# A change to a kernel

A Trainium2 kernel in raw Bass. Each change is traced through the code before it is run; then its result is given, and at the end why.

## The inputs

From the reference program:

~~~python
D_MODEL = 1024
BATCH = 1
SEQ = 256
DEPTH = 2
LRU_WIDTH = D_MODEL // 2
LRU_HEADS = 8
LRU_HEAD_DIM = LRU_WIDTH // LRU_HEADS
CONV_WIDTH = 4
LRU_C = 8.0
RWKV_WIDTH = D_MODEL // 2
RWKV_HEAD_DIM = 64
RWKV_HEADS = RWKV_WIDTH // RWKV_HEAD_DIM
DECAY_LORA = 64
AAA_LORA = 64
GATE_LORA = 128
RWKV_IN = 3 * RWKV_WIDTH + DECAY_LORA + AAA_LORA + GATE_LORA
EVEN_IN = 2 * LRU_WIDTH + RWKV_IN
GN_EPS = 64e-5
DIFF_HEAD_DIM = 64
DIFF_HEADS = D_MODEL // (2 * DIFF_HEAD_DIM)
DIFF_V_DIM = 2 * DIFF_HEAD_DIM
QKV_DIM = 2 * DIFF_HEADS * 2 * DIFF_HEAD_DIM + DIFF_HEADS * DIFF_V_DIM
ROPE_DIM = DIFF_HEAD_DIM // 4
ROPE_THETA = 500000.0
Q_BLOCK = 128
FFN_DIM = 2816
N_EXPERTS = 8
TOP_K = 2
EXPERT_DIM = 3584
RMS_EPS = 1e-6
F32 = jnp.float32
GRID_W = 64
CTX_LEN = 256
QBLK = 128
ROPE_THETA_2 = 10000.0
EPS = 1e-6
POOL_GROUPS = 4
POOL_CH = 64
POOL_DIM = POOL_GROUPS * POOL_CH
POOL_WINDOWS = (2, 4, 8, 16)
HEAD_DIM = 64
GQA_HEADS = 12
GQA_KV_HEADS = 4
MLA_HEADS = 8
MLA_V = 64
def setup_inputs(seed=0):
    out = dict(first_inputs(seed))
    for name, value in second_inputs(seed + 1).items():
        if name != "x":
            out[name + "_2"] = value
    return out
def setup_inputs(seed=0):
    import zlib
    import numpy as np
    out = dict(_drawn_inputs(seed))
    spreads = {}
    factors = {'e_gate_a_b': 8.0,
     'e_gate_x_b': 8.0,
     'e_k_k': 4.963,
     'e_k_a': 2.825,
     'e_gn_w': 3.714,
     'e_gn_b': 3.824,
     'o_k_norm': 3.162,
     'o_lambda_q1': 2.693,
     'o_subln': 3.998,
     'ctx_2': 3.295,
     'l0_ada_b_2': 4.057,
     'l0_norm_mix_2': 5.975,
     'l0_norm_ffn_2': 2.684,
     'l0_pool_scale_2': 5.824,
     'l0_q_gain_2': 8.0,
     'l0_k_gain_2': 8.0,
     'l1_ada_b_2': 4.533,
     'l1_norm_mix_2': 8.0,
     'l1_norm_ffn_2': 2.964,
     'l1_mla_q_a_gain_2': 8.0,
     'l1_mla_kv_a_gain_2': 8.0,
     'l1_mla_w_uq_2': 4.619,
     'l1_mla_q_gain_2': 8.0,
     'l1_mla_k_gain_2': 8.0,
     'l1_na_q_gain_2': 8.0,
     'l1_na_k_gain_2': 8.0,
     'l1_na_rpb_2': 40.765}
    for name, (base, spread) in spreads.items():
        noise = np.random.default_rng([zlib.crc32(name.encode()), seed]).standard_normal(out[name].shape)
        drawn = base * np.exp(spread * noise) if base else spread * noise
        out[name] = jnp.asarray(drawn.astype(out[name].dtype))
    for name, factor in factors.items():
        out[name] = (out[name] * factor).astype(out[name].dtype)
    return out
~~~

## The kernel

This version passes the check below. Parts that the changes do not touch are left out, as marked.

~~~python
import math
import numpy as np
import concourse.bass as bass
from concourse import mybir
from contextlib import ExitStack
P = 128
D = 1024
KD = D // P
T = 256
NT = T // P
F_FFN = 2816
N_EXP = 8
# ... lines 13 to 65 left out
CONSTS = [("ident", 128), ("headones", 128), ("ones", 128), ("mask4", 512), ("level", 6 * 128),
# ... lines 67 to 77 left out
def program(nc, x_in, ctx_in, pos_in, pack_in, const_in, band_in, bias_in, stream_in, out):
# ... lines 79 to 87 left out
    with ctx:
# ... lines 89 to 103 left out
        with nc.sbuf_tensor("arena", [P, ARENA], f32) as arena:
# ... lines 105 to 110 left out
        psum = ctx.enter_context(nc.psum_tensor("psum", [P, 8, 512], f32))
        sems = {}
        def sem(name):
            if name not in sems:
                sems[name] = ctx.enter_context(nc.semaphore(name))
            return sems[name]
# ... lines 117 to 137 left out
        ident = cst("ident")
# ... lines 139 to 252 left out
        def raw_turn_pe(pe):
            for j in range(NT):
                pe.wait_ge(sem("route_x"), j + 1)
                for c in range(KD):
                    ins = pe.transpose(raw_ps(c)[:, j * P:(j + 1) * P], x_tm[:, j, c * P:(c + 1) * P], ident)
# ... lines 258 to 290 left out
        def idle_pe(pe, n, bank=7, cols=512):
            for _ in range(n):
                pe.matmul(psum[:, bank, 0:cols], ident, cst("mask4")[:, 0:cols], start=True, stop=True)
        def norm_pe(pe, k, xn=xn, bank=0):
            pe.wait_ge(sem("norm_xn"), k + 1)
            for c in range(KD):
                for j in range(NT):
                    ins = pe.transpose(psum[:, bank + c // 2, (c % 2) * T + j * P:(c % 2) * T + j * P + P],
                                       xn[:, j, c * P:(c + 1) * P], ident)
# ... lines 300 to 641 left out
        def ada_tr_pe(pe, l):
            pe.wait_ge(sem("ada_rows"), l + 2)
            for c in range(COLS // P):
                ins = pe.transpose(psum[:, 6 + l, c * P:(c + 1) * P], ada_rows[l][:, c * P:(c + 1) * P], ident)
# ... lines 646 to 769 left out
        def head_rows_pe(pe):
            for c in range(4):
                ins = pe.matmul(psum[32 * c:32 * c + 32, 7, 0:P], cst("headones")[:, 0:P:4], ident, start=True, stop=True)
# ... lines 773 to 783 left out
        def cols_dve(dve):
            def S(ins, name="dve_step"):
                step(dve, ins, name)
# ... lines 787 to 800 left out
            for half in range(2):
                hr = slice(64 * half, 64 * half + 64)
                S(dve.tensor_copy(eye_c[hr], ident[hr, hr]))
# ... lines 804 to 822 left out
            def S(ins, name="dve_step"):
                step(dve, ins, name)
# ... lines 825 to 852 left out
            def S(ins, name="pool_step"):
                step(pool, ins, name)
# ... lines 855 to 897 left out
            def S(ins, name="dve_step"):
                step(dve, ins, name)
# ... lines 900 to 974 left out
        def rwkv_in_pe(pe):
# ... lines 976 to 987 left out
            idle_pe(pe, 2)
# ... lines 989 to 996 left out
            idle_pe(pe, 2)
# ... lines 998 to 1008 left out
        def rwkv_pairs_pe(pe, j):
# ... lines 1010 to 1012 left out
            for a in range(4):
                for c in range(4):
                    src = (ps[:, 8 + c, tk], Bm[:, c, tk], Km[:, c, tk], PR[:, c, j, 0, :])[a]
                    ins = pe.transpose(psum[:, a, c * P:(c + 1) * P], src, ident)
# ... lines 1017 to 1078 left out
                            pe.matmul(psum[rows, b, at], XT[rows, 4 * g + h, :], Yb[rows, 4 * g + h, :], start=True, stop=True)
                        ins = pe.matmul(psum[rows, b + 1, at], Yb[rows, 4 * g + h, :], XT[rows, 4 * g + h, :],
                                        start=True, stop=True)
                ins.then_inc(sem("inv_xy"), 1)
            for m in range(N_INV + 2):
                if m < N_INV:
                    products(m)
                if m >= 2:
                    updates(m - 2)
        def rwkv_uw_pe(pe, j):
            pe.wait_ge(sem("inv_x"), 4 + N_INV)
            b = 2 * j
            for h in range(8):
                pb, c = hd(h)
                for cc in range(2):
                    rows = chunk(cc)
                    pe.matmul(psum[pb:pb + 64, (b, 4 + j)[cc], c * CH:(c + 1) * CH], Pt[rows, j, h * 64:h * 64 + 64],
                              XT[rows, 8 * j + h, :], start=True, stop=True)
            for h in range(8):
                for cc in range(2):
                    rows = chunk(cc)
                    ins = pe.matmul(psum[rows, b + 1, yo(h):yo(h) + 64], XT[rows, 8 * j + h, :],
                                    GVb[rows, j, h * 64:h * 64 + 64], start=True, stop=True)
            ins.then_inc(sem("rw_uw"), 1)
        def rwkv_chunk_pe(pe, n):
            j, rows = n // 2, chunk(n % 2)
            pe.wait_ge(sem("rw_uwev"), NT)
            if n:
                pe.wait_ge(sem("seq_m"), n)
            for h in range(8):
                pb, c = hd(h)
                ins = pe.matmul(psum[rows, 4 + h % 2, c * 64:c * 64 + 64], WTb[pb:pb + 64, j, c, rows],
                                Ms[pb:pb + 64, c, :], start=True, stop=True)
            ins.then_inc(sem("seq_y"), 1)
            for h in range(8):
                pb, c = hd(h)
                hs = slice(h * 64, h * 64 + 64)
                pe.matmul(psum[pb:pb + 64, 1, c * 64:c * 64 + 64], Kt[rows, j, hs], Vt[rows, j, hs],
                          start=(c == 0), stop=False)
            if n:
                pe.wait_ge(sem("seq_ev"), n)
            for h in range(8):
                pb, c = hd(h)
                pe.matmul(psum[pb:pb + 64, 2 + h % 2, c * 64:c * 64 + 64], Ms[pb:pb + 64, c, :],
                          PR[pb:pb + 64, c, j, 1, rows], start=True, stop=True)
            pe.wait_ge(sem("seq_yv"), n + 1)
            for h in range(8):
                pb, c = hd(h)
                ins = pe.matmul(psum[pb:pb + 64, 1, c * 64:c * 64 + 64], Bt[rows, j, h * 64:h * 64 + 64],
                                Ysb[rows, yo(h):yo(h) + 64], start=False, stop=(c == 3))
            ins.then_inc(sem("seq_ms"), 1)
            for h in range(8):
                pb, c = hd(h)
                o = psum[pb:pb + 64, 0, c * 64:c * 64 + 64]
                pe.matmul(o, Vt[rows, j, h * 64:h * 64 + 64], Q4[rows, j, h, 3, :], start=True, stop=False)
# ... lines 1134 to 1139 stand in the diff
            for j in range(NT):
                rwkv_gv_pe(pe, j)
            inverse_pe(pe)
            for j in range(NT):
                rwkv_uw_pe(pe, j)
            for n in range(2 * NT):
                rwkv_chunk_pe(pe, n)
                ada_pe(pe, 0, ADA_SPLIT + 2 * n, ADA_SPLIT + 2 * n + 2)
        def rwkv_act(act):
            for j in range(NT):
                act.wait_ge(sem("rw_tm"), j + 1)
                act.wait_ge(sem("pool_out"), 1)
                for a in range(4):
                    ins = act.activation(tm4[a][:, j, :], psum[:, a, :], ACT.Copy)
                ins.then_inc(sem("rw_tmev"), 1)
            for j in range(NT):
                act.wait_ge(sem("rw_gv"), j + 1)
                act.activation(GVb[:, j, :], psum[:, j, :], ACT.Copy).then_inc(sem("rw_gvev"), 1)
            for m in range(N_INV):
                g = m % 4
                act.wait_ge(sem("inv_y"), 4 + m + 1)
                if m >= 4:
                    act.wait_ge(sem("inv_xy"), m - 3)
                act.activation(Yb[:, 4 * g:4 * g + 4, :], psum[:, m % 2, 0:256].rearrange("p (h t) -> p h t", h=4),
                               ACT.Copy).then_inc(sem("inv_yc"), 1)
            for j in range(NT):
                act.wait_ge(sem("rw_uw"), j + 1)
                for cc in range(2):
                    act.activation(WTb[:, j, :, chunk(cc)],
                                   psum[:, (2 * j, 4 + j)[cc], 0:256].rearrange("p (c t) -> p c t", c=4), ACT.Copy)
                act.activation(Ub[:, j, :], psum[:, 2 * j + 1, :], ACT.Copy).then_inc(sem("rw_uwev"), 1)
        def inverse_dve(dve):
            def S(ins, name="dve_step"):
                step(dve, ins, name)
            def level(l, g):
                j, hs = g // 2, slice(4 * (g % 2), 4 * (g % 2) + 4)
                lv = level_c[:, l, :].unsqueeze(1).to_broadcast([P, 4, CH])
                S(dve.tensor_tensor(AbT[:, 4 * g:4 * g + 4, :], Q4[:, j, hs, 0, :], lv, MUL), "inv_a")
            def four(b):
                return psum[:, b, 0:256].rearrange("p (h t) -> p h t", h=4)
            eye = eye_c.unsqueeze(1).to_broadcast([P, 4, CH])
            for g in range(4):
                gs = slice(4 * g, 4 * g + 4)
                level(0, g)
                S(dve.tensor_tensor(XT[:, gs, :], eye, AbT[:, gs, :], SUB))
            for g in range(4):
                gs = slice(4 * g, 4 * g + 4)
                dve.wait_ge(sem("inv_y"), g + 1)
                S(dve.tensor_tensor(X[:, gs, :], eye, four(g % 2), SUB), "inv_x")
                level(1, g)
            for m in range(N_INV):
                l, g = 1 + m // 4, m % 4
                gs = slice(4 * g, 4 * g + 4)
                if l < 5:
                    dve.wait_ge(sem("inv_y"), 4 + m + 1)
# ... lines 1195 to 1201 left out
            def S(ins, name="dve_step"):
                step(dve, ins, name)
# ... lines 1204 to 1263 left out
            def S(ins, name="dve_step"):
                step(dve, ins, name)
# ... lines 1266 to 1317 left out
            at = 0
            for s, w in enumerate(f["widths"]):
                for i in next_pieces(f, s):
                    piece_act(act, f, i)
                slot_used(act, f["n0"] + s)
                b, tiles = 4 * ((s + f["turn"]) % 2), f["tiles"][s]
                if s == 0:
                    act.wait_ge(sem("norm_xn"), 3)
                for j in range(tiles):
                    ins = act.activation(dst[:, j, at:at + w], psum[:, b + j, 0:w], ACT.Copy, scale=rstd_x[:, j:j + 1])
                ins.then_inc(sem(f["tag"] + "_ev"), 1)
                at += w
                for n in after.get(s, ()):
                    root_act(act, n)
        def split_proj_pe(pe, f):
            for s, w in enumerate(f["widths"]):
                if s >= 2:
                    pe.wait_ge(sem(f["tag"] + "_ev"), s - 1)
                for half in range(2):
                    if s == 0:
                        pe.wait_ge(sem("px_lo"), half + 1)
                    i = 2 * s + half
                    b = i % f["n"]
                    pe.wait_ge(sem("piece_lo"), f["piece0"] + i + 1)
                    for j in range(f["tiles"][s]):
                        dst = psum[:, 4 * ((s + f["turn"]) % 2) + j, 0:w]
                        for k in range(KD // 2):
                            hi, lo = f["hi"][:, b, k * w:(k + 1) * w], f["lo"][:, (b + 2) % f["n"], k * w:(k + 1) * w]
                            xh, xl = f["x"](half * (KD // 2) + k, j)
                            pe.matmul(dst, xh, hi, start=(i % 2 == 0 and k == 0), stop=False)
                            pe.matmul(dst, xh, lo, start=False, stop=False)
                            ins = pe.matmul(dst, xl, hi, start=False, stop=(half == 1 and k == KD // 2 - 1))
                    ins.then_inc(w_used[(f["n0"] + s) % RING] if half else sem("piece_mm"), 1)
        hn_ss = sm("hn_ss", 64)
        def head_norm_dve(dve, v, sq, groups, width, gain):
            ssq = hn_ss[:, 0:groups]
            step(dve, dve.tensor_tensor(sq, v, v, MUL), "dve_step")
            step(dve, dve.tensor_reduce(ssq, sq, AX.X, ADD), "dve_step")
            rstd = inverse_root_dve(dve, ssq, width)
            step(dve, dve.tensor_tensor(v, v, rstd.unsqueeze(2).to_broadcast([P, groups, width]), MUL), "dve_step")
            if gain is not None:
                step(dve, dve.tensor_tensor(v, v, gain.unsqueeze(1).to_broadcast([P, groups, width]), MUL), "dve_step")
        def rope_dve(dve, x1, x2, cos, sin, tmp, shape):
            a, b = tmp
            step(dve, dve.tensor_tensor(a, x1, sin, MUL), "dve_step")
            step(dve, dve.tensor_tensor(b, x2, sin, MUL), "dve_step")
            step(dve, dve.tensor_tensor(x1, x1, cos, MUL), "dve_step")
            step(dve, dve.tensor_tensor(x2, x2, cos, MUL), "dve_step")
            step(dve, dve.tensor_tensor(x1, x1, b, SUB), "dve_step")
            step(dve, dve.tensor_tensor(x2, x2, a, ADD), "dve_step")
        qkv = ar(6144, 6144, "p (j n) -> p j n", j=NT)
        dQT = ar(12288, 2048, "p (c t) -> p c t", c=8)
        dKT = ar(14336, 2048, "p (c t) -> p c t", c=8)
        dP = ar(16384, 1024, "p (u i k) -> p u i k", u=2, i=2)
        dA = ar(17408, 512, "p (u k) -> p u k", u=2)
        dAT = ar(17920, 512, "p (u b q) -> p u b q", u=2, b=2)
# ... lines 1374 to 1379 stand in the diff
        rp_a, rp_k, rp_r = sm("rp_a", 16), sm("rp_k", 16), sm("rp_r", 16)
        posf = sm("posf", 2)
        lam2, nlam = sm("lam2", 2), sm("nlam", 1)
        subg, subc = sm("subg", 128), sm("subc", 1)
        d_mx, d_rs, d_rc = sm("d_mx", 4), sm("d_rs", 4), sm("d_rc", 4)
        junk = sm("junk", 64)
        ADA_1 = 13
        N_QKV = QKV // COLS
        qkv_split = split_proj("qkv", "qkv", [COLS] * N_QKV, [NT] * N_QKV, 4, 12288, 18432,
                               lambda k, j: [x[:, k, j * P:(j + 1) * P] for x in (x_hi, x_lo)], E_PIECES, NB_FFN,
                               mm0=len(E_STEPS))
        dsq0 = ar(24576, 1024)
        o_split = split_out("o_out", hT, 10240, 17408, 6144, 8192, E_PIECES + 2 * N_QKV)
        def diff_cols_dve(dve):
            def S(ins, name="dve_step"):
                step(dve, ins, name)
            S(dve.tensor_copy(posf, pos_i[:, :]))
            for j in range(NT):
                S(dve.tensor_scalar(rp_a[:, 8 * j:8 * j + 8], cst("freq"), posf[:, j:j + 1], None, MUL))
            magic = 1.5 * 2.0 ** 23
            S(dve.tensor_scalar(rp_k, rp_a, 1.0 / (2.0 * math.pi), magic, MUL, ADD))
            S(dve.tensor_scalar(rp_k, rp_k, -magic, None, ADD))
            c1 = 6.28125
            c2 = float(np.float32(2.0 * math.pi - c1))
            c3 = 2.0 * math.pi - c1 - c2
            S(dve.scalar_tensor_tensor(rp_r, rp_k, -c1, rp_a, MUL, ADD))
            S(dve.scalar_tensor_tensor(rp_r, rp_k, -c2, rp_r, MUL, ADD))
            S(dve.scalar_tensor_tensor(rp_r, rp_k, -c3, rp_r, MUL, ADD))
            S(dve.tensor_scalar(rp_r, rp_r, 3.1415925, -3.1415925, MIN, MAX))
            S(dve.tensor_scalar(rp_a, rp_r, -1.0, None, MUL))
            S(dve.tensor_tensor(rp_a, rp_a, rp_r, MAX))
            S(dve.tensor_scalar(rp_a, rp_a, -1.0, math.pi / 2, MUL, ADD))
            for n, (a, b) in enumerate((("o_lambda_q1", "o_lambda_k1"), ("o_lambda_q2", "o_lambda_k2"))):
                S(dve.tensor_tensor_reduce(junk, mat(a), mat(b), 1.0, 0.0, MUL, ADD, lam2[:, n:n + 1]),
                  "df_cols" if n else "dve_step")
            S(dve.tensor_scalar(subg, mat("o_subln"), 1.0 - LAMBDA_INIT, None, MUL))
            route_tables_dve(dve)
            dve.wait_ge(sem("df_sin"), 1)
            S(dve.tensor_tensor(nlam, lam2[:, 1:2], lam2[:, 0:1], SUB))
            S(dve.tensor_scalar(nlam, nlam, -LAMBDA_INIT, None, ADD))
        def diff_cols_act(act):
            act.wait_ge(sem("df_cols"), 1)
            act.activation(rope_s, rp_r, ACT.Sin)
            act.activation(rope_c, rp_a, ACT.Sin)
            act.activation(lam2, lam2, ACT.Exp).then_inc(sem("df_sin"), 1)
        def diff_dve(dve):
            def S(ins, name="dve_step"):
                step(dve, ins, name)
            first_pieces_dve(dve, qkv_split, 1, 2)
            raw_root_dve(dve)
            first_pieces_dve(dve, qkv_split, 2, qkv_split["n"])
            diff_cols_dve(dve)
            ada_z_dve(dve, 1)
            for s in range(N_QKV):
                for i in next_pieces(qkv_split, s):
                    piece_dve(dve, qkv_split, i)
                if s in (2, 3, 5, 6):
                    part, j = s // 4, (s + 1) % 3 % 2
                    name = ("o_q_norm", "o_k_norm")[part]
                    dve.wait_ge(sem("qkv_ev"), s + 1)
                    v = qkv[:, j, part * D:(part + 1) * D].rearrange("p (g d) -> p g d", g=16)
                    head_norm_dve(dve, v, dsq0.rearrange("p (g d) -> p g d", g=16), 16, 64, mat(name))
                    cos, sin = [t[:, 8 * j:8 * j + 8].unsqueeze(1).to_broadcast([P, 16, 8]) for t in (rope_c, rope_s)]
                    tmp = [dsq0[:, 128 * i:128 * i + 128].rearrange("p (g d) -> p g d", g=16) for i in range(2)]
                    rope_dve(dve, v[:, :, 0:8], v[:, :, 8:16], cos, sin, tmp, None)
# ... lines 1445 to 1453 stand in the diff
                S(dve.tensor_reduce(d_mx[:, b:b + 2], psum[:, b:b + 2, 0:w], AX.X, MAX))
                S(dve.tensor_scalar(d_mx[:, b:b + 2], d_mx[:, b:b + 2], -0.125, None, MUL), "df_max")
            def difference(n):
                u, b, w = n % 2, 2 * (n % 2), P * (D_UNITS[n][0] + 1)
                dve.wait_ge(sem("df_exp"), n + 1)
                if n >= 2:
                    dve.wait_ge(sem("df_t"), n - 1)
                S(dve.reciprocal(d_rc[:, b:b + 2], d_rs[:, b:b + 2]))
                S(dve.tensor_scalar(d_rc[:, b + 1:b + 2], d_rc[:, b + 1:b + 2], nlam[:, 0:1], None, MUL))
                S(dve.tensor_scalar(dP[:, u, 1, 0:w], dP[:, u, 1, 0:w], d_rc[:, b + 1:b + 2], None, MUL))
                S(dve.scalar_tensor_tensor(dA[:, u, 0:w], dP[:, u, 0, 0:w], d_rc[:, b:b + 1], dP[:, u, 1, 0:w], MUL, ADD),
                  "df_attn")
            for n in range(N_DU + 1):
                if n < N_DU:
# ... lines 1468 to 1473 stand in the diff
                v = dO[:, j, :].rearrange("p (g d) -> p g d", g=8)
                S(dve.tensor_tensor(v, v, rstd[:, 8 * j:8 * j + 8].unsqueeze(2).to_broadcast([P, 8, P]), MUL), "df_on")
            dve.wait_ge(sem("mix_tr"), 1)
            S(dve.tensor_scalar(hT[:, 4:8, 0:T], psum[:, 2:4, :].rearrange("p b (c t) -> p (b c) t", c=2), subc, None, MUL),
              "mix_fm")
            out_split_dve(dve, o_split, lambda: ada_mods_dve(dve, 1))
        def diff_act(act):
            first_pieces_act(act, qkv_split, 0, 3)
            raw_hi_act(act, 2, lambda c: vec("o_ln_mix", c), x_hi)
            first_pieces_act(act, qkv_split, 3, qkv_split["n"])
            raw_squares_act(act)
            diff_cols_act(act)
            split_proj_act(act, qkv_split, qkv, {s: [16] for s in (2, 3, 5, 6)})
            act.wait_ge(sem("heads_tr"), 1)
            act.activation(dQT, psum[:, 0:4, :].rearrange("p b (c t) -> p (b c) t", c=2), ACT.Copy)\
               .then_inc(sem("q_fm"), 1)
            act.wait_ge(sem("heads_tr"), 2)
            act.activation(dKT[:, 4:8, :], psum[:, 6:8, :].rearrange("p b (c t) -> p (b c) t", c=2), ACT.Copy)\
               .then_inc(sem("q_fm"), 1)
            def exps(n):
                u, b, w = n % 2, 2 * (n % 2), P * (D_UNITS[n][0] + 1)
                act.wait_ge(sem("df_max"), n + 1)
                if n >= 2:
                    act.wait_ge(sem("df_attn"), n - 1)
                for i in range(2):
                    ins = act.activation(dP[:, u, i, 0:w], psum[:, b + i, 0:w], ACT.Exp, bias=d_mx[:, b + i:b + i + 1],
                                         scale=0.125, accum_out=d_rs[:, b + i:b + i + 1])
                ins.then_inc(sem("df_exp"), 1)
            def turned(n):
                u, nb = n % 2, D_UNITS[n][0] + 1
                act.wait_ge(sem("df_t"), n + 1)
                if n >= 2:
                    act.wait_ge(sem("df_pv"), n - 1)
                act.activation(dAT[:, u, 0:nb, :], psum[:, 4 + u, 0:nb * P].rearrange("p (b q) -> p b q", q=P), ACT.Copy)\
                   .then_inc(sem("df_tev"), 1)
            def out(n):
                j, h = D_UNITS[n]
                src = psum[:, 4 + n % 2, 2 * P:3 * P]
                act.wait_ge(sem("df_pv"), n + 1)
                act.activation(dsq[:, n, :], src, ACT.Square, accum_out=hn_ss[:, 8 * j + h:8 * j + h + 1])
                act.activation(dO[:, j, h * P:(h + 1) * P], src, ACT.Copy).then_inc(sem("df_o"), 1)
            for n in range(N_DU + 2):
                if n < N_DU:
                    exps(n)
                if n == N_DU:
                    act.activation(junk[:, 0:2], cst("freq")[:, 0:2], ACT.Sqrt)
                if 0 <= n - 1 < N_DU:
                    turned(n - 1)
                if 0 <= n - 2 < N_DU:
                    out(n - 2)
            root_act(act, 16)
            ada_rows_act(act, 1)
            act.wait_ge(sem("mix_tr"), 1)
            act.activation(hT[:, 0:4, 0:T], psum[:, 0:2, :].rearrange("p b (c t) -> p (b c) t", c=2), ACT.Copy, scale=subc)\
               .then_inc(sem("mix_fm_act"), 1)
            act.wait_ge(sem("mix_fm_act"), 1)
            out_split_act(act, o_split, ("mix_fm", 2))
        def diff_pe(pe):
            split_proj_pe(pe, qkv_split)
            for part in range(2):
                pe.wait_ge(sem("df_rope"), part + 1)
                pe.wait_ge(sem("qkv_ev"), N_QKV - 1 + part)
                for c in range(8):
                    for j in range(NT):
                        at = (c % 2) * T + j * P
# ... lines 1539 to 1550 stand in the diff
                    pb = 64 * i
                    pe.matmul(psum[:, b + i, 0:w], dQT[pb:pb + 64, h, j * P:(j + 1) * P], dKT[pb:pb + 64, h, 0:w],
                              start=True, stop=False)
                for i in range(2):
                    ins = pe.matmul(psum[:, b + i, w - P:w], ident, cst("causal"), start=False, stop=True)
                ins.then_inc(sem("df_s"), 1)
            def turn(n):
                (j, h), u = D_UNITS[n], n % 2
                if n >= 2:
                    pe.wait_ge(sem("df_o"), n - 1)
                pe.wait_ge(sem("df_attn"), n + 1)
                for b in range(j + 1):
                    ins = pe.transpose(psum[:, 4 + u, b * P:(b + 1) * P], dA[:, u, b * P:(b + 1) * P], ident)
                ins.then_inc(sem("df_t"), 1)
            def values(n):
                (j, h), u = D_UNITS[n], n % 2
                pe.wait_ge(sem("df_tev"), n + 1)
                for b in range(j + 1):
                    ins = pe.matmul(psum[:, 4 + u, 2 * P:3 * P], dAT[:, u, b, :],
                                    qkv[:, b, 2 * D + h * P:2 * D + (h + 1) * P], start=(b == 0), stop=(b == j))
                ins.then_inc(sem("df_pv"), 1)
# ... lines 1572 to 1579 stand in the diff
                    turn(n - 2)
                if 0 <= n - 3 < N_DU:
                    values(n - 3)
            ada_pe(pe, 1, ADA_1, ADA_SLOTS)
            for j in range(NT):
                pe.wait_ge(sem("df_on"), j + 1)
                for c in range(8):
                    at = (c % 2) * T + j * P
                    ins = pe.transpose(psum[:, c // 2, at:at + P], dO[:, j, c * P:(c + 1) * P], ident)
            ins.then_inc(sem("mix_tr"), 1)
            ada_tr_pe(pe, 1)
            pe.wait_ge(sem("mix_fm"), 2)
            pe.wait_ge(sem("mix_fm_act"), 1)
            out_split_pe(pe, o_split, None, {(1, 1, BY_BANK): lambda: route_turn_pe(pe, 0), (1, 1, 6): lambda: route_logits_pe(pe, 0)})
        logit = sm("logit", 17)
        top = sm("top", 16)
        topf = sm("topf", 4)
        gts = sm("gts", 4)
        oneh = sm("oneh", 8)
        over, rank = sm("over", 8), sm("rank", 8)
        topi = sb("topi", 16, u32)
        plan_i = ar(9888, 16).bitcast(i32)
        plan_f = sm("plan_f", 16)
        xe = ar(6144, KD * CAP, "p (k s) -> p k s", k=KD)
        pick = parts(7168, NT * CAP, "p (j s) -> p j s", j=NT)
        giveT = parts(7680, NT * CAP, "p (j t) -> p j t", j=NT)
        row_parts = parts(2048, 4096, "p (k t) -> p k t", k=KD)
        oute_hi = parts(7936, D, "p (h n) -> p h n", h=2)
        oute_lo = [row_parts[:, 2 * h:2 * h + 2, 0:T] for h in range(2)]
        gate_s, gate_t = sm("gate_s", 1), sm("gate_t", NT)
        NV = MAX_VISITS + 1
        tables = mat("gate_x")
        before = tables[:, 0:P]
        vsel, vpos, vwgt = [tables[:, P + 2 * NV * i:P + 2 * NV * (i + 1)] for i in range(3)]
        sel, pos, wgt = [t[:, 0:2 * N_EXP].rearrange("p (e j) -> p e j", j=NT) for t in (vsel, vpos, vwgt)]
        firsts = tables[:, 256:272].rearrange("p (j e) -> p j e", j=NT)
        gates, chosen = tables[:, 272:280], tables[:, 280:296]
        ss_rest, root_bias = sm("ss_rest", 1), sm("root_bias", 1)
        xe_hi, xe_lo = [parts(27648 + D * i, D, "p (k s) -> p k s", k=KD) for i in range(2)]
        AHEAD, POOL_LRU = 4, 3
        INDEX_AT, GATHER_AT = 6, 8
        x_rows = nc.dram_tensor("x_rows", (NT * P, D), f32).ap()
        slot_x = ar(0, D)
        token_of = tables[:, 296:300].rearrange("p (j n) -> p j n", j=NT)
        slot_rstd, slot_index = ar(9908, 1), ar(9910, 1).bitcast(i32)
        PAIRS = NB_EXP // 2
        wp_hi, wp_lo = [parts(O_SPLIT + i * 4 * D, 4 * D, "p (q n) -> p q n", q=1) for i in range(2)]
        e_silu, e_h = [ar(10240 + 2 * CAP * i, 2 * CAP) for i in range(2)]
        eh_hi, eh_lo = [parts(10752 + 2 * CAP * i, 2 * CAP, "p (b t) -> p b t", b=2) for i in range(2)]
        tot = ar(9856, 8)
        which = ar(10144, 24, "p (n e) -> p n e", e=N_EXP)
        which_tmp = ar(10168, 48, "p (n e) -> p n e", e=N_EXP)
        CTX_AT = 3
        def chunks_at(p):
            return [2 * (p - GATHER_AT), 2 * (p - GATHER_AT) + 1] if 0 <= p - GATHER_AT < KD // 2 else []
        def ctx_parts_at(p):
# ... lines 1636 to 1687 left out
        def moe_transpose_pe(pe, at, p, chunks=(), ctx_parts=(), index=False):
            pe.wait_ge(sem("moe_h32"), at[2] + 1)
            for h in range(2):
                ins = pe.transpose(psum[:, 7, h * P:(h + 1) * P], e_h[:, h * P:(h + 1) * P], ident)
            spare = [psum[:, 7, 2 * P:3 * P], psum[:, 7, 3 * P:4 * P]]
            if p in (1, 2):
                ins = pe.transpose(spare[0], pick[:, p - 1, :].bitcast(f32), ident)
# ... lines 1695 to 1702 left out
            for dst, k in zip(spare, chunks):
                ins = pe.transpose(dst, slot_x[:, k * P:(k + 1) * P], ident)
            for dst, (c, j) in zip(spare, ctx_parts):
                ins = pe.transpose(dst, xn[:, j, c * P:(c + 1) * P], ident)
# ... lines 1707 to 1719 left out
        def route_turn_pe(pe, j):
            pe.wait_ge(sem("route_x"), ROUTE_X + 1 + 2 * j)
            for c in range(KD):
                ins = pe.transpose(psum[:, 4 + c // 4, (c % 4) * P:(c % 4) * P + P], x_tm[:, j, c * P:(c + 1) * P], ident)
                if c % 4 == 3:
                    ins.then_inc(sem("norm_tr"), 1)
        def route_logits_pe(pe, j):
# ... lines 1727 to 1732 left out
            if j == 0:
                ins = pe.matmul(psum[:, 6, 2 * P:2 * P + 1], cst("iota"), ident[:, 0:1], start=True, stop=True)
            ins.then_inc(sem("moe_routed"), 1)
        def route_tables_dve(dve):
            def S(ins, name="dve_step"):
                step(dve, ins, name)
# ... lines 1739 to 1776 left out
            def S(ins, name="dve_step"):
                step(dve, ins, name)
# ... lines 1779 to 1788 left out
            def S(ins, name="dve_step"):
                step(dve, ins, name)
# ... lines 1791 to 1829 left out
        def moe_pe(pe):
            pe.sem_inc(sem("moe_dn"), AHEAD)
            def first_sum(j, hf):
                pe.matmul(psum[:, 2 * j + hf, :], ident, x_tm[:, j, hf * 512:(hf + 1) * 512], start=True, stop=False)
# ... lines 1834 to 1843 left out
            idle_pe(pe, 1, 5, 256)
# ... lines 1845 to 1847 left out
            idle_pe(pe, 1, 6)
# ... lines 1849 to 2038 left out
            def S(ins, name="pool_step"):
                step(pool, ins, name)
# ... lines 2041 to 2050 left out
            def S(ins, name="pool_step"):
                step(pool, ins, name)
# ... lines 2053 to 2067 left out
            def S(ins, name="pool_step"):
                step(pool, ins, name)
# ... lines 2070 to 2136 left out
        def spread_diag_dve(dve, layer, idx, cond, diag):
            d3 = diag.rearrange("p (c n) -> p c n", c=8)
            for c in range(8):
                ins = dve.tensor_scalar(d3[:, c, :], ident, mod[layer][:, 8 * idx + c, cond:cond + 1], None, MUL)
# ... lines 2141 to 2156 left out
        def attn_pe(pe, units, probs, pT, between={}):
# ... lines 2158 to 2166 left out
            def turn(n):
# ... lines 2168 to 2170 left out
                for i in range(2):
                    pe.wait_ge(sem("at_norm"), 2 * (u0 + n) + i + 1)
                    for c in range(units[n]["keys"] // P):
                        ins = pe.transpose(psum[:, 4 + 2 * b + i, c * P:(c + 1) * P], probs[:, b, i, c * P:(c + 1) * P],
                                           ident)
# ... lines 2176 to 2233 left out
            def S(ins, name="dve_step"):
                step(dve, ins, name)
# ... lines 2236 to 2322 left out
        def l0_unit_pe(pe, u):
            q, cond = L0_UNITS[u]
            pe.wait_ge(sem("l0_x_lo"), 1 if cond else 3)
            if q >= 2:
                pe.wait_ge(sem("l0_ev"), L0_UNITS.index((q - 2, cond)) + 1)
            xh, xl = l0_x[cond]
            for half in range(2):
                i = 2 * q + half
                pe.wait_ge(sem("piece_lo"), L0_PIECE0 + i + 1)
                for j in range(NT):
                    dst = psum[:, l0_bank(q, cond) + j, 0:COLS]
                    tk = slice(j * P, (j + 1) * P)
                    for k in range(KD // 2):
                        kk = half * (KD // 2) + k
                        hi, lo = [t[:, i % 4, k * COLS:(k + 1) * COLS] for t in (l0_hi, l0_lo)]
                        pe.matmul(dst, xh[:, kk, tk], hi, start=(kk == 0), stop=False)
                        pe.matmul(dst, xh[:, kk, tk], lo, start=False, stop=False)
                        ins = pe.matmul(dst, xl[:, kk, tk], hi, start=False, stop=(kk == KD - 1))
            if cond:
                ins.then_inc(sem("l0_pj"), 1)
            else:
                ins.then_inc(w_used[l0_slot(q) % RING], 1)
        def l0_ev_act(act, u):
            q, cond = L0_UNITS[u]
            if cond:
                act.wait_ge(sem("l0_pj"), q + 1)
            else:
                slot_used(act, l0_slot(q))
            b, at = l0_bank(q, cond), L0_ORDER[q] * COLS
            act.activation(g_in[:, 2 * cond:2 * cond + 2, at:at + COLS], psum[:, b:b + 2, 0:COLS], ACT.Copy)\
               .then_inc(sem("l0_ev"), 1)
        def l0_turn_pe(pe, chunks, name):
            for c in chunks:
                for j in range(4):
                    ins = pe.transpose(psum[:, c, j * P:(j + 1) * P], g_in[:, j, T + c * P:T + (c + 1) * P], ident)
            if name:
                ins.then_inc(sem(name), 1)
        def pool_pe(pe, m):
            for g in range(4):
                pb = 64 * (g % 2)
                for i in range(NT):
                    ins = pe.matmul(psum[pb:pb + 64, m, (g // 2) * T:(g // 2) * T + T],
                                    g_in[:, 2 * m + i, 64 * g:64 * g + 64], band[:, g, i, :],
                                    start=(i == 0), stop=(i == NT - 1))
            ins.then_inc(sem("pool_d"), 1)
        def l0_pe(pe):
            for u in range(len(L0_UNITS)):
                l0_unit_pe(pe, u)
                if u == 0:
                    norm_pe(pe, 4, l0_xn)
            pe.wait_ge(sem("l0_heads"), 3)
            pe.wait_ge(sem("l0_ev"), 6)
            l0_turn_pe(pe, (1, 6, 7), None)
            pe.wait_ge(sem("l0_ev"), 8)
            l0_turn_pe(pe, (2, 3, 4, 5), "heads_tr")
            pe.wait_ge(sem("band_in"), 16)
            pool_pe(pe, 0)
            pe.wait_ge(sem("q_fm"), 3)
            pool_pe(pe, 1)
            pe.wait_ge(sem("k_fm"), 2)
            pe.wait_ge(sem("l0_heads"), 4)
            for j in range(4):
                ins = pe.transpose(psum[:, 5, j * P:(j + 1) * P], g_in[:, j, T:T + P], ident)
            ins.then_inc(sem("l0_q0"), 1)
            pe.wait_ge(sem("pool_dev"), 1)
            def pooled():
                for m in range(2):
                    for c in range(2):
                        ins = pe.matmul(psum[:, 6 + m, c * T:c * T + T], mat("pool_w")[:, c * P:(c + 1) * P],
                                        dT[:, m, c, :], start=True, stop=True)
                ins.then_inc(sem("pool_y"), 1)
            def pooled_out():
                pe.wait_ge(sem("q_fm"), 5)
                pe.wait_ge(sem("pool_yev"), 1)
            attn_pe(pe, l0_units(), g_probs, g_pT, between={1: pooled, 2: lambda: pe.wait_ge(sem("q_fm"), 4), 3: pooled_out})
            pe.wait_ge(sem("at_o"), at_n["pe"])
            def part(k, j, hf):
                dst, cols = psum[:, 2 * j + hf, :], slice(hf * 512, hf * 512 + 512)
                if k < G_PLAIN:
                    return pe.matmul(dst, mixT[k][:, j * P:(j + 1) * P], g_weights(slot_of, k)[:, cols],
                                     start=(k == 0), stop=False)
                xh, xl = g_xh(k)[:, j // 2, (j % 2) * P:(j % 2) * P + P], g_mix(k)[:, j * P:(j + 1) * P]
                hi, lo = g_hi(k)[:, cols], g_weights(r_slot, k)[:, cols]
                pe.matmul(dst, xh, hi, start=False, stop=False)
                pe.matmul(dst, xh, lo, start=False, stop=False)
                return pe.matmul(dst, xl, hi, start=False, stop=(k == KD - 1))
            def rows(ks, j, hf):
                for k in ks:
                    ins = part(k, j, hf)
                return ins
            ctx_banks = [(j, hf) for j in (2, 3) for hf in range(2)]
            slot_ready(pe, n_out)
            for k in range(4):
                if k >= G_PLAIN:
                    pe.wait_ge(sem("piece_lo"), G_PIECE0 + k - G_PLAIN + 1)
                for j, hf in ctx_banks:
                    part(k, j, hf)
            spread_pe(pe, 0, gdiag, 0)
            pe.wait_ge(sem("piece_lo"), G_PIECE0 + KD - G_PLAIN)
            for j, hf in ctx_banks:
                ins = rows(range(4, KD), j, hf)
                if hf:
                    ins.then_inc(sem("out_tile"), 1)
                if (j, hf) == (2, 1):
                    spread_pe(pe, 1, gdiag, 2)
            pe.wait_ge(sem("spread_ev"), 1)
            for hf in range(2):
                ins = rows(range(KD), 0, hf)
            ins.then_inc(sem("out_tile"), 1)
            norm_pe(pe, 5, bank=4)
            pe.wait_ge(sem("spread_ev"), 2)
            rows(range(KD), 1, 0).then_inc(sem("out_tile"), 1)
            for n, ks in enumerate((range(0, 3), range(3, 6), range(6, 8))):
                rows(ks, 1, 1).then_inc(w_used[(n_out + n) % RING], 1)
        G_PLAIN = 2
        G_PIECE0 = L0_PIECE0 + 8
        n_out = FIRST["l0_out"]
        r_slot = [r_ring[:, r * SLOT:(r + 1) * SLOT] for r in range(RING)]
        MIX_AT = (25600, 26112, 26624, 27136, 6144, 6656, 7680, 8192)
# ... lines 2442 to 2464 left out
        def l0_act(act):
# ... lines 2466 to 2495 left out
            act.wait_ge(sem("heads_tr"), 3)
            act.activation(gQT[:, 1:6, :], psum[:, 1:6, :], ACT.Copy).then_inc(sem("q_fm"), 1)
            act.wait_ge(sem("pool_d"), 2)
            act.activation(dT.rearrange("p m c t -> p m (c t)"), psum[:, 0:2, :], ACT.Copy).then_inc(sem("pool_dev"), 1)
            act.wait_ge(sem("l0_q0"), 1)
            act.activation(gQT[:, 0, :], psum[:, 5, :], ACT.Copy).then_inc(sem("q_fm"), 1)
            def pooled_out():
# ... lines 2503 to 2506 left out
                ins.then_inc(sem("q_fm"), 1)
# ... lines 2508 to 2510 left out
            def S(ins, name="dve_step"):
                step(dve, ins, name)
# ... lines 2513 to 2528 left out
        def l0_dve(dve):
            def S(ins, name="dve_step"):
                step(dve, ins, name)
# ... lines 2532 to 2545 left out
            dve.wait_ge(sem("heads_tr"), 3)
            S(dve.tensor_copy(gKT, psum[:, 6:8, :]), "k_fm")
# ... lines 2548 to 2597 left out
        def last_turn_pe(pe, j):
            pe.wait_ge(sem("norm_xn"), 8 + j)
            for c in range(KD):
                ins = pe.transpose(last_ps(j, c), last_rows[:, j, c * P:(c + 1) * P], ident)
                if c % 4 == 3 or j and c % 2:
                    ins.then_inc(sem("norm_tr"), 1)
        def last_ffn_pe(pe):
            last_turn_pe(pe, 0)
            idle_pe(pe, 3, 2)
            last_turn_pe(pe, 1)
            idle_pe(pe, 1, 2)
# ... lines 2609 to 2712 left out
        def pair_pe(pe):
            pe.wait_ge(sem("x_lo"), 2)
            for i in range(N_PAIR):
# ... lines 2716 to 2720 left out
                if turn:
# ... lines 2722 to 2725 left out
                    for j in range(NT):
                        ins = pe.transpose(psum[:, 6 + c % 2, j * P:(j + 1) * P], turned_rows(n, j, c), ident)
# ... lines 2728 to 2934 left out
        def l1_pe(pe):
# ... lines 2936 to 2945 left out
            for c in range(2):
                for j in range(4):
                    ins = pe.transpose(psum[:, 2 + c, j * P:(j + 1) * P],
                                       m_in[:, j, C_CKV + c * P:C_CKV + (c + 1) * P], ident)
            ins.then_inc(sem("heads_tr"), 1)
# ... lines 2951 to 2960 left out
            for c in range(3):
                for j in range(NT):
                    at = (c % 2) * T + j * P
                    ins = pe.transpose(psum[:, 2 + c // 2, at:at + P], m_in[:, j, C_CQ + c * P:C_CQ + (c + 1) * P], ident)
            ins.then_inc(sem("heads_tr"), 1)
# ... lines 2966 to 2978 left out
            def keys(h0):
                for h in range(h0, h0 + 4):
                    for j in range(4):
                        ins = pe.transpose(psum[0:96, 4 + h - h0, j * P:(j + 1) * P], mk[:, j, 96 * h:96 * h + 96], ident)
                ins.then_inc(sem("heads_tr"), 1)
# ... lines 2984 to 2990 left out
            for h in range(8):
                for j in range(NT):
                    at = (h % 2) * T + j * P
                    ins = pe.transpose(psum[0:96, h // 2, at:at + P], mq[:, j, 96 * h:96 * h + 96], ident)
            ins.then_inc(sem("heads_tr"), 1)
# ... lines 2996 to 2998 left out
            for c in range(4):
                for j in range(NT):
                    at = (c % 2) * T + j * P
                    ins = pe.transpose(psum[:, 2 + c // 2, at:at + P], m_in[:, j, C_NQ + c * P:C_NQ + (c + 1) * P], ident)
            ins.then_inc(sem("heads_tr"), 1)
            def na_keys():
                pe.wait_ge(sem("l1_dve"), L1_NK)
                pe.wait_ge(sem("l1_act"), L1_FM + 3)
                for c in range(4):
                    for j in range(4):
                        ins = pe.transpose(psum[:, 4 + c, j * P:(j + 1) * P], m_in[:, j, C_NK + c * P:C_NK + (c + 1) * P],
                                           ident)
                ins.then_inc(sem("heads_tr"), 1)
# ... lines 3012 to 3062 left out
            act.wait_ge(sem("heads_tr"), L1_FM0 + 3)
            act.activation(mkT[0:96, 0:4, :], psum[0:96, 4:8, :], ACT.Copy).then_inc(sem("l1_act"), 1)
            root_act(act, 16)
            act.wait_ge(sem("heads_tr"), L1_FM0 + 4)
            act.activation(mqT[0:96], psum[0:96, 0:4, :].rearrange("p b (h t) -> p (b h) t", h=2), ACT.Copy,
                           scale=96.0 ** -0.5).then_inc(sem("l1_act"), 1)
            act.wait_ge(sem("heads_tr"), L1_FM0 + 5)
# ... lines 3070 to 3072 left out
                act.wait_ge(sem("heads_tr"), L1_FM0 + 7)
# ... lines 3074 to 3078 left out
            def S(ins, name="dve_step"):
                step(dve, ins, name)
# ... lines 3081 to 3088 left out
            def S(ins, name="dve_step"):
                step(dve, ins, name)
# ... lines 3091 to 3123 left out
            dve.wait_ge(sem("heads_tr"), L1_FM0 + 1)
# ... lines 3125 to 3135 left out
            dve.wait_ge(sem("heads_tr"), L1_FM0 + 2)
# ... lines 3137 to 3156 left out
            dve.wait_ge(sem("heads_tr"), L1_FM0 + 6)
# ... lines 3158 to 3231 left out
        def _(pe):
# ... lines 3233 to 3245 left out
            idle_pe(pe, 6)
            ffn_pe(pe, 0, "e_ffn")
            raw_turn_pe(pe)
            idle_pe(pe, 2, 2)
# ... lines 3250 to 3334 left out
def constants():
# ... lines 3336 to 3341 left out
    put("ident", s == t)
# ... lines 3343 to 3466 left out
~~~

## The check

Each version is built for the chip and then run in the instruction-level simulator with its race detector on. The run must end, and the outputs must be finite and agree with the reference within bounds. A version can fail by a data race, a semaphore race, a deadlock, NaN or inf, wrong values, a read of memory that it has not written, or a refusal by the build. The simulator fills memory that was never written with NaN and refuses most reads of bytes that still belong to an earlier tile.

## Change 1, to the kernel above

~~~diff
--- before.py
+++ after.py
@@ -1134,6 +1134,7 @@
                 ins = pe.matmul(o, Ysb[rows, yo(h):yo(h) + 64], Q4[rows, j, h, 1, :], start=False, stop=True)
             ins.then_inc(sem("seq_o"), 1)
         def rwkv_pe(pe):
+            idle_pe(pe, 2)
             pe.wait_ge(sem("rw_dve"), RW_FM)
             for j in range(NT):
                 rwkv_pairs_pe(pe, j)
@@ -1374,6 +1375,7 @@
         dsq = ar(18432, 2048, "p (n d) -> p n d", d=P)
         D_UNITS = [(j, h) for j in range(NT) for h in range(8)]
         N_DU = len(D_UNITS)
+        SUB_AT = 8
         dO = ar(22528, 2048, "p (j n) -> p j n", j=NT)
         pos_i = sb("pos_i", NT, i32)
         rope_c, rope_s = sm("rope_c", 16), sm("rope_s", 16)
@@ -1445,9 +1447,8 @@
                     if j:
                         dve.sem_inc(sem("df_rope"), 1)
             dve.wait_ge(sem("heads_tr"), 2)
-            S(dve.tensor_copy(dKT[:, 0:4, :], psum[:, 4:6, :].rearrange("p b (c t) -> p (b c) t", c=2)), "k_fm")
-            dve.wait_ge(sem("df_sub"), 1)
-            S(dve.tensor_copy(subc, psum[:, 6, 0:1]))
+            for b in range(2):
+                S(dve.tensor_copy(dKT[:, 2 * b:2 * b + 2, :], psum[:, 4 + b, :].rearrange("p (c t) -> p c t", c=2)), "k_fm")
             def maxima(n):
                 b, w = 2 * (n % 2), P * (D_UNITS[n][0] + 1)
                 dve.wait_ge(sem("df_s"), n + 1)
@@ -1468,6 +1469,9 @@
                     maxima(n)
                 if n:
                     difference(n - 1)
+                if n == SUB_AT:
+                    dve.wait_ge(sem("df_sub"), 1)
+                    S(dve.tensor_copy(subc, psum[:, 6, 0:1]))
             dve.wait_ge(sem("df_o"), N_DU)
             rstd = inverse_root_dve(dve, hn_ss[:, 0:16], 128)
             for j in range(NT):
@@ -1539,12 +1543,14 @@
                         ins = pe.transpose(psum[:, 4 * part + c // 2, at:at + P],
                                            qkv[:, j, part * D + c * P:part * D + (c + 1) * P], ident)
                 ins.then_inc(sem("heads_tr"), 1)
-            pe.wait_ge(sem("q_fm"), 2)
-            pe.wait_ge(sem("k_fm"), 1)
-            pe.transpose(psum[:, 6, 0:P], subg, ident).then_inc(sem("df_sub"), 1)
+            pe.wait_ge(sem("q_fm"), 1)
             def scores(n):
                 (j, h), b = D_UNITS[n], 2 * (n % 2)
                 w = P * (j + 1)
+                if h < 4:
+                    pe.wait_ge(sem("k_fm"), 1 + h // 2)
+                else:
+                    pe.wait_ge(sem("q_fm"), 2)
                 if n >= 2:
                     pe.wait_ge(sem("df_exp"), n - 1)
                 for i in range(2):
@@ -1572,8 +1578,12 @@
             for n in range(N_DU + 3):
                 if n < N_DU:
                     scores(n)
+                if n == 0:
+                    pe.wait_ge(sem("q_fm"), 2)
                 if n < ADA_1:
                     ada_pe(pe, 1, n, n + 1)
+                if n == SUB_AT - 2:
+                    pe.transpose(psum[:, 6, 0:P], subg, ident).then_inc(sem("df_sub"), 1)
                 if n == N_DU:
                     idle_pe(pe, 1, 6)
                 if 0 <= n - 2 < N_DU:
~~~

### Trace

1. The diff, hunk by hunk.
 a. `rwkv_pe` gains `idle_pe(pe, 2)` before `pe.wait_ge(sem("rw_dve"), RW_FM)`: two matmuls into PSUM bank 7, 512 columns.
 b. A constant `SUB_AT = 8`.
 c. `diff_dve`: the single copy of banks 4 and 5 into `dKT[:, 0:4]` becomes two copies, each incrementing `k_fm`. The `df_sub` wait and the `subc` copy leave this place.
 d. `diff_dve` loop: at n == 8, wait `df_sub` and copy bank 6 column 0 to `subc`.
 e. `diff_pe`: the waits on `q_fm` 2 and `k_fm` 1 and the `subg` transpose leave. `q_fm` 1 is waited, and `scores` gets waits by head.
 f. `diff_pe` loop: wait `q_fm` 2 at n == 0, and the `subg` transpose at n == 6 into bank 6.

2. Hunk a. Operands `ident` and `cst("mask4")` are constants that existing `idle_pe` calls already use, and the output is one full bank, 512 fp32. Does another engine still read bank 7 here? `rwkv_in_pe` already contains two such calls, but lines 998 to 1008 follow the last one and are left out, so the last user of bank 7 is not visible. This stays open, without evidence of a fault.

3. Hunk c, shapes. For b = 0 the destination is `dKT[:, 0:2, :]`, [128, 2, 256], and the source is `psum[:, 4, :]` seen as c = 2, t = 256. For b = 1 it is `dKT[:, 2:4, :]` from bank 5. The transposes write chunk c to bank `4 * part + c // 2` at `(c % 2) * T + j * P`, so with part 1 chunks 0,1 are in bank 4 and 2,3 in bank 5. The layout agrees. VectorE may read PSUM.

4. Hunk e, can a score read a `dKT` chunk too early? h = 0,1 wait `k_fm` 1, chunks 0,1; h = 2,3 wait `k_fm` 2; h = 4..7 wait `q_fm` 2, which ACT gives after copying `dKT[:, 4:8]`. For n = 8 (j = 1, h = 0) the waits are long met. `dQT` is covered by `q_fm` 1, which also frees banks 0 to 3 for scores(0) and scores(1). Each chunk is closed by its own wait.

5. Can `turn` overwrite bank 4 or 5 while DVE copies it? turn(0) comes at n = 2 after scores(2), which has waited for `k_fm` 2. Both copies have completed. Bank 4 and then bank 5 are free.

6. Hunk f, bank 6 and bank 7. ACT's copy of `psum[:, 6:8, :]` is over at `q_fm` 2, waited at n == 0 before `ada_pe`. `ada_pe` is not printed; `ada_tr_pe` uses `6 + l`, bank 7 for l = 1, and the existing `idle_pe(pe, 1, 6)` at n = 16 precedes the last ada slots, which points to bank 7 for ada. The `subg` transpose at n = 6 thus appears alone in bank 6. `idle_pe` at n = 16 follows scores(15), which waits `df_exp` 14; exps(13) waits `df_max` 14, which DVE gives in iteration 13, after its n = 8 copy.

7. Does `df_sub` deadlock? DVE stops at n = 8 after maxima(8) and difference(7). PE reaches n = 6 with scores(6) needing `df_exp` 5, then the transpose, with nothing needed from DVE beyond iteration 8. `subc` is read after `mix_tr`, which needs `df_on`, produced by DVE after the loop. `subg` was written in `diff_cols_dve`, before the `df_rope` steps that PE waits for. No cycle, and no early read.

8. `k_fm` is a counter with a global name: `sem(name)` returns one semaphore for each name. Who else uses it? `l0_dve` has `S(dve.tensor_copy(gKT, psum[:, 6:8, :]), "k_fm")`, and `l0_pe` has `pe.wait_ge(sem("k_fm"), 2)`. The neighbours show counts continue across layers: diff uses `heads_tr` 1, 2 and l0 waits for 3; diff uses `q_fm` 1, 2 and l0 waits for 3. So before the change `k_fm` was 1 after diff and 2 after the `gKT` copy. Now it is 2 after diff and 3 after the `gKT` copy. The wait for 2 in `l0_pe` was not raised, so it passes before that copy has begun.

9. What did that wait guard? After it PE goes on to `attn_pe`, whose scores must read `gKT`, and to `pooled`, which writes `psum[:, 6 + m, ...]`, banks 6 and 7, the very banks the DVE copy reads. The PSUM page of the Trainium skill says a TensorE write and a VectorE read of one bank and quadrant at once raise a collision. Does another wait order them?
 - `q_fm` 3 is ACT's copy of banks 1 to 6; it says nothing of DVE.
 - `pool_dev` and `l0_q0`/`q_fm` 4 come from ACT or PE.
 - `heads_tr` 3 only starts the DVE copy.
 - `l0_heads` 4 would order it only if its increment is on DVE after the copy. Its producer is in left-out lines (2532 to 2545 or 2548 to 2597).
 The first waits in `attn_pe` are left out too.

10. Can `l0_heads` 4 come before the copy? It marks query chunk 0, transposed apart from the others after `k_fm`. `heads_tr` 3 itself needs `l0_ev` 8, so DVE may normalise chunk 0 while PE transposes, before waiting `heads_tr` 3. With that order nothing printed separates the `gKT` write from the first score's read. With the other order the wait was redundant and the fault is hidden. The presence of a separate wait on `k_fm` favours the first reading but does not prove it.

11. Is it a semaphore race? All `k_fm` increments are by DVE, in order; the value 2 is reached by one definite increment. It is not a hang either, as the wait is met early. A lost order between PE and DVE on `gKT` and banks 6 and 7 is a data race.

12. Weighing. The diff layer itself appears sound. The stale threshold in `l0_pe` is the main fault, and the new idle matmuls on bank 7 add a smaller unseen risk of the same kind. The forecast is a data race in the l0 attention, PE against DVE, with a remaining chance that `l0_heads` 4 supplies the order.

Verdict before the run: it fails with a data race (chance of passing: 27 in 100).

### Result

The version failed with a data race.

~~~text
RaceCondition: Single-core race (core 0)
READ(arena) without proper synchronization with prior op WRITE(arena) which is DVE instruction #1809, but this READ is only synchronized with DVE instructions through #1808.
Prior Instruction I-17246 : DVE TensorCopy wait:S[heads_tr]>=3 out=[dt.float32@arena_set+2048:[[29805, 128], [1, 1024]]] in=[dt.float32@psum_set+3072:[[4096, 128], [1, 1024]]]  update:S[k_fm]++1
Current Instruction I-6040 :  PE Matmult wait:S[pool_dev]>=1 out=[dt.float32@psum_set:[[4096, 128], [1, 512]]] in=[dt.float32@arena_set+2048:[[29805, 64], [1, 512]], dt.float32@arena_set+12800:[[29805, 64], [1, 128]]] start_tensor_calc=True stop_tensor_calc=True tile_size=(64, 128) tile_position=(0, 0) 
~~~

## Trying a fix

Step 8 found it. The prior write is DVE #1809, the `gKT` copy that raises `k_fm` to 3; the PE Matmult is synchronized only through #1808, because `l0_pe` still waits for `k_fm` 2. That threshold must become 3; no other printed `k_fm` wait is stale.

~~~diff
--- before.py
+++ after.py
@@ -2390,5 +2390,5 @@
             pe.wait_ge(sem("q_fm"), 3)
             pool_pe(pe, 1)
-            pe.wait_ge(sem("k_fm"), 2)
+            pe.wait_ge(sem("k_fm"), 3)
             pe.wait_ge(sem("l0_heads"), 4)
             for j in range(4):
~~~

Two diff copies and the `gKT` copy bring `k_fm` to 3, so the raised wait orders the copy before the scores and before the later writes to banks 6 and 7. `heads_tr` 3 is given by PE before this wait, so no cycle appears. The remaining risk is another `k_fm` user in left-out lines, or a later fault hidden by this one; neither looks likely. Chance of passing: 90 in 100.

The patched version passed the check.

The run confirms that the raised wait removes the race and brings no deadlock in the simulator; the patched version was not run on a chip. It cures the fault and keeps every hunk of the change; PE waits for the `gKT` copy as before it. No run tested a hunk alone. Giving the first `dKT` copy a semaphore of its own, with the `k_fm` waits in `scores` changed to match, would also restore the count; that was not run.

## Why change 1 failed

One name is one semaphore, so its count runs on across layers and a threshold counts every increment of that name, whichever layer makes it. That follows from `sem(name)`. Before the change, the second `k_fm` increment was the `gKT` copy itself, so the wait for 2 protected the first scores. The Trainium skill's overview adds that engines are independent and need semaphores between them; a chip could read stale `gKT`, depending on timing.

The trace in hindsight. The forecast was right, and step 8 decided it. Step 9 has a false phrase: "ACT's copy of banks 1 to 6"; `psum[:, 1:6, :]` is banks 1 to 5. The conclusion there is untouched. Its "only if its increment is on DVE after the copy" is too narrow, since an increment by another engine that had waited for the copy would order it too, and the lines it names for the producer of `l0_heads` are a guess. Step 10 guessed at left-out lines whether `l0_heads` 4 comes after the copy; the message settles that it does not supply the order. Step 9's possible meeting of `pooled` with the copy in banks 6 and 7 is not in the message; in the patched version the wait for 3 precedes `pooled`. Step 2's doubt about `idle_pe(pe, 2)` and bank 7 rested on left-out lines; the patched version leaves that call alone and passes the check.

To carry over. When a change adds or removes increments of a semaphore, as by splitting one into two, recount every later wait on that name through the whole program, other layers included, because a threshold left as it was may then be met too early, or too late or never.
